# A change to a kernel

A Trainium2 kernel in Tile. Each change is traced through the code before it is run; then its result is given, and at the end why.

## The inputs

From the reference program:

~~~python
D_MODEL = 1024
BATCH = 1
SEQ = 256
DEPTH = 2
GRID_W = 64
CTX_LEN = 256
N_HEADS = 8
N_KV_HEADS = 2
HEAD_DIM = 128
Q_PER_KV = N_HEADS // N_KV_HEADS
ROPE_THETA = 10000.0
Q_BLOCK = 128
GLA_HEADS = 4
GLA_DK = D_MODEL // 2 // GLA_HEADS
GLA_DV = D_MODEL // GLA_HEADS
GLA_RANK = 16
GLA_TAU = 16.0
GLA_CHUNK = 64
CONV_CH = D_MODEL
CONV_WIDTH = 31
D_FF = -(-8 * D_MODEL // (3 * 256)) * 256
ALPHA = (2.0 * DEPTH) ** 0.25
BETA = (8.0 * DEPTH) ** -0.25
NORM_EPS = 1e-6
ATT_Q = N_HEADS * HEAD_DIM
ATT_KV = N_KV_HEADS * HEAD_DIM
GLA_K = GLA_HEADS * GLA_DK
GLA_V = GLA_HEADS * GLA_DV
N_BRANCH = 3
MEM_SPLITS = (ATT_KV, ATT_KV, GLA_K, GLA_V, 2 * GLA_RANK)
REST_SPLITS = (ATT_Q, GLA_K, GLA_V, 2 * CONV_CH, N_BRANCH * D_MODEL)
MEM_COLS = sum(MEM_SPLITS)
IN_COLS = MEM_COLS + sum(REST_SPLITS)
HEAD_DIM_2 = 64
FOX_HEADS = 4
NSA_HEADS = 8
NSA_KV_GROUPS = 2
DIL_HEADS = 4
MIX_WIDTH = (FOX_HEADS + NSA_HEADS + DIL_HEADS) * HEAD_DIM_2
ROPE_THETA_2 = 500000.0
def setup_inputs(seed=0):
    out = dict(first_inputs(seed))
    for name, value in second_inputs(seed + 1).items():
        if name != "x":
            out[name + "_2"] = value
    return out
def setup_inputs(seed=0):
    import zlib
    import numpy as np
    out = dict(_drawn_inputs(seed))
    spreads = {}
    factors = {'ctx': 3.836,
     'c_ctx': 3.323,
     'b_ada': 3.673,
     'q_norm': 39.428,
     'k_norm': 42.207,
     'gla_w_a2': 8.0,
     'gla_b_a': 5.391,
     'gla_norm': 60.843,
     'conv_b_dw': 8.0,
     'conv_ln_g': 31.841,
     'conv_ln_b': 28.435,
     'b_nsa_gate_2': 8.0,
     'cmp_pos_k_2': 4.086,
     'conv_b_2': 4.732}
    for name, (base, spread) in spreads.items():
        noise = np.random.default_rng([zlib.crc32(name.encode()), seed]).standard_normal(out[name].shape)
        drawn = base * np.exp(spread * noise) if base else spread * noise
        out[name] = jnp.asarray(drawn.astype(out[name].dtype))
    for name, factor in factors.items():
        out[name] = (out[name] * factor).astype(out[name].dtype)
    return out
~~~

## The kernel

This version passes the check below. Parts that the changes do not touch are left out, as marked.

~~~python
import math
from contextlib import ExitStack, contextmanager
import numpy as np
import concourse.bass as bass
import concourse.tile as tile
from concourse import mybir
F32 = mybir.dt.float32
F32R = mybir.dt.float32r
BF16 = mybir.dt.bfloat16
I32 = mybir.dt.int32
U8 = mybir.dt.uint8
AF = mybir.ActivationFunctionType
ALU = mybir.AluOpType
AX = mybir.AxisListType.X
PSUM = bass.MemoryType.PSUM
D = 1024
NEG = -1e30
EPS = 1e-6
N_PROJ2 = 2844
NROPE2 = 22
def together(**groups):
    return {t: g for g, tags in groups.items() for t in tags.split()}
SHARE = {
    'com': together(b4='tm bc qT sr x', th='th tg'),
    'mix': together(k2='kg vg kgT qgT mk', ch='a2 ga kw o z', gp='G p'),
    'ff': together(z='z tm'),
    'sec': together(h2='p pt qk zh zl'),
}
# ... lines 29 to 35 stand in the diff
    'mix': dict(k2=5, ch=4, lgh=2, lgl=2, st=4, gp=8, AT=3, qn=3, yc=9, mem=2, rtab=4),
    'ff': dict(z=11, zz=4, fth=4),
    'sec': dict(h2=22, proj=2, s2=4, s1=4, s1b=2, gx=2, lf=3, rp=4, vec2=2),
    'pg': dict(g=4),
    'pt': dict(t=4),
}
class Layout:
    def __init__(self):
        self.tiles, self.at = [], {}
    def add(self, name, w, nk, ncol):
        K, N = w.shape
        rows = []
        for c in range(0, N, ncol):
            row = []
            for k in range(0, K // 128, nk):
                t = w[k * 128:(k + nk) * 128, c:c + ncol]
                t = t.reshape(-1, 128, t.shape[1]).transpose(1, 0, 2)
                full = np.zeros((128, 2048), w.dtype)
                full[:, :t.shape[1] * t.shape[2]] = t.reshape(128, -1)
                row.append(len(self.tiles))
                self.tiles.append(full)
            rows.append(row)
        self.at[name] = rows
# ... lines 59 to 63 left out
    at = np.cumsum([0, 256, 256, 256, 4, 512, 128, 128, 128, 128, 128, 128, 24, 256, 256, 256])
# ... lines 65 to 67 left out
P2 = dict(nq=0, kc=512, ks=640, kw=768, dq=896, dk=1152, fq=1408, fk=1664, vs=1920, vw=2048, vc=2176, fv=2304,
# ... lines 69 to 91 left out
V2 = dict(an=0, fn=8, posk=16, posv=32, cw=48)
def constants():
# ... lines 94 to 114 left out
    at, parts, n = {}, [], 0
    for k, v in c.items():
        v = np.ascontiguousarray(np.broadcast_to(v, (128, v.shape[1])), dtype=np.float32)
        at[k] = (n, v.shape[1])
        parts.append(v)
        n += v.shape[1]
    return np.concatenate(parts, 1), at
LATER = 4000
class Core:
    def __init__(self, tc):
        self.tc, self.nc, self.n = tc, tc.nc, 0
    def tile(self, pool, shape, dt=F32, tag=None, bufs=None):
        self.n += 1
        kind = pool.name.rstrip('0123456789')
        tag = SHARE.get(kind, {}).get(tag, tag)
        n = bufs or BUFS[kind].get(tag, 1)
        return pool.tile(list(shape), dt, name=f"{tag}_{self.n}", tag=tag, bufs=n)
    @contextmanager
    def later(self, n):
        at = self.tc.cur_priority
# ... lines 135 to 137 left out
    def load(self, src, at=0, n=1024):
        raw = self.tile(self.W, [128, 1024], F32, 'raw')
# ... lines 140 to 147 left out
            hi = self.tile(self.W, [128, 1024], F32R, 'hi')
# ... lines 149 to 155 left out
        t.matmul(ps, a[0], b[0], start=first, stop=False)
        t.matmul(ps, a[0], b[1], start=False, stop=False)
        t.matmul(ps, a[1], b[0], start=False, stop=last)
    def gemm_f(self, ps, w, c0, X):
        for k, (hi, lo) in enumerate(w):
            self.mm3(ps, (hi[:, c0:c0 + 128], lo[:, c0:c0 + 128]), X(k), k == 0, k == len(w) - 1)
    def gemm_t(self, pss, X, tiles):
        k0 = 0
        for last, make in [(i == len(tiles) - 1, m) for i, m in enumerate(tiles)]:
            w = make()
            for t, ps in enumerate(pss):
                s = slice(t * 128, t * 128 + 128)
                for k, b in enumerate(w):
# ... lines 169 to 171 left out
    def small(self, fam, n=8):
        return self.tile(self.S, [128, 8], F32, 's_' + fam)[:, :n]
    def rsqrt(self, v, eps, fam, n=1):
        a, b = self.small(fam, n), self.small(fam, n)
        self.nc.vector.tensor_scalar(a, v, eps, None, op0=ALU.add)
        self.nc.gpsimd.tensor_tensor(b, a, self.mhalf[:, :n], op=ALU.pow)
        return b
    def stats(self, chunks, fam):
        st = self.tile(self.S, [128, 2, 6], F32, 'st_' + fam)
        for i, c in enumerate(chunks):
            self.nc.vector.bn_stats(st[:, i], c)
        mv = self.small(fam)
        self.nc.vector.bn_aggr(mv[:, :2], st[:, :len(chunks)])
        return mv
    def square_mean(self, mv, fam):
        m2 = self.small(fam, 1)
        self.nc.vector.scalar_tensor_tensor(m2, mv[:, 0:1], mv[:, 0:1], mv[:, 1:2], op0=ALU.mult, op1=ALU.add)
        return m2
    def halves(self, x):
        return [x[:, :512], x[:, 512:]]
    def pair(self):
        t = self.tile(self.A, [128, 2, 8, 256], F32R, 'b16')
        return t[:, 0], t[:, 1]
    def row_tile(self, r):
        b = self.tile(self.A, [128, D], F32, 'bc')
        self.nc.sync.dma_start(b, r.to_broadcast([128, D]))
        return b
    def split(self, shape, src, tag, scale=None, pool=None):
        pool = pool or self.P
        hi = self.tile(pool, shape, F32R, tag + 'h')
        lo = self.tile(pool, shape, F32R, tag + 'l')
        self.split_to(hi, lo, src, scale)
        return hi, lo
    def split_to(self, hi, lo, src, scale=None):
        if scale is None:
            self.nc.scalar.copy(hi, src)
            self.nc.vector.tensor_sub(lo, src, hi.bitcast(F32))
        else:
            self.nc.scalar.activation(hi, src, AF.Copy, scale=scale)
            self.nc.vector.scalar_tensor_tensor(lo, src, scale, hi.bitcast(F32), op0=ALU.mult, op1=ALU.subtract)
class Second(Core):
    def positions(self, pos):
        nc = self.nc
        pi = self.tile(self.S, [128, 2], I32, 'pi')
        with nc.allow_non_contiguous_dma(reason="256 positions"):
            nc.sync.dma_start(pi, pos.rearrange("o (t p) -> p (o t)", p=128))
        pf = self.tile(self.S, [128, 2], F32, 'pf')
        nc.vector.tensor_copy(pf, pi)
        ang = self.tile(self.S, [128, 2, 8], F32, 'ang')
        for t in range(2):
            nc.vector.tensor_scalar(ang[:, t], self.c('freq'), pf[:, t:t + 1], None, op0=ALU.mult)
        k = self.tile(self.S, [128, 2, 8], F32, 'angk')
        big = 1.5 * 2.0 ** 23
        nc.vector.tensor_scalar(k, ang, 1.0 / (2 * math.pi), big, op0=ALU.mult, op1=ALU.add)
        nc.vector.tensor_scalar(k, k, big, None, op0=ALU.subtract)
        rest = 2 * math.pi
        for bits in (8, 9, 10, 24):
            m, e = math.frexp(rest)
            part = math.ldexp(round(math.ldexp(m, bits)), e - bits)
            rest -= part
            nc.vector.scalar_tensor_tensor(ang, k, -part, ang, op0=ALU.mult, op1=ALU.add)
        lim = 3.1415925
        nc.vector.tensor_scalar(ang, ang, lim, -lim, op0=ALU.min, op1=ALU.max)
        self.cs2 = self.tile(self.S, [128, 2, 2, 8], F32, 'cs2')
        neg = self.tile(self.S, [128, 2, 8], F32, 'angn')
        nc.vector.scalar_tensor_tensor(neg, ang, -1.0, ang, op0=ALU.mult, op1=ALU.max)
        nc.vector.tensor_scalar(neg, neg, -1.0, math.pi / 2, op0=ALU.mult, op1=ALU.add)
        nc.scalar.activation(self.cs2[:, 0], neg, AF.Sin)
        nc.scalar.activation(self.cs2[:, 1], ang, AF.Sin)
    def consts2(self):
        nc = self.nc
        self.identb = self.tile(self.P, [128, 128], BF16, 'identb')
        nc.vector.tensor_copy(self.identb, self.c('ident'))
        self.cmb = []
        for t in range(2):
            b = self.tile(self.P, [128, 512], BF16, f'cmb{t}')
            nc.vector.tensor_copy(b, self.c(f'cm{t}'))
# ... lines 249 to 261 stand in the diff
            for t in range(2):
                for j in range(2):
                    k = kp * 2 + j
                    nc.tensor.transpose(ps[:, j, t * 128:t * 128 + 128], xn[t][:, k * 128:k * 128 + 128], self.ident)
            for j in range(2):
                k = kp * 2 + j
                self.split_to(hi[:, k], lo[:, k], ps[:, j], g[:, k:k + 1])
        return hi, lo
# ... lines 270 to 286 stand in the diff
        nc = self.nc
        src = lambda name, c=0, k=0: W[at[name][c][k]]
        v = self.vec2[l]
        rb = self.tile(self.P, [128, 28], F32, 'rowb')
        nc.sync.dma_start(rb, row[:, 2048:].to_broadcast([128, 28]))
        hT = self.rms_hT(X, v[:, V2['an']:V2['an'] + 8])
        xs = lambda k: (hT[0][:, k], hT[1][:, k])
        pr = [self.tile(self.P, [128, N_PROJ2], F32, 'proj', bufs=2) for _ in range(2)]
        for c in range(6):
            n = 512 if c < 5 else 284
            pss = [self.tile(self.PG, [128, 512], F32, 'g')[:, :n] for _ in range(2)]
            self.gemm_t(pss, xs, [lambda h=h: self.weights(src('in' if c < 5 else 'inr', c if c < 5 else 0, h), 4, n) for h in range(2)])
            for t in range(2):
                nc.scalar.copy(pr[t][:, c * 512:c * 512 + n], pss[t])
        self.rope(pr)
        oT = self.attend(l, pr, v, rb, src)
        xs = lambda k: (oT[0][:, k], oT[1][:, k])
        def out(c):
            ps = [self.tile(self.PG, [128, 512], F32, 'g') for _ in range(2)]
            self.gemm_t(ps, xs, [lambda h=h: self.weights(src('out', c, h), 4, 512) for h in range(2)])
            return ps
        self.add_rms(X, out, row[:, :D])
# ... lines 309 to 311 left out
        for f in range(11):
            cc = []
            for half in range(2):
                w = self.weights(src('up', 2 * f + half), 8, 256)
# ... lines 316 to 319 left out
                for m in range(2):
                    ft = half * 22 + f * 2 + m
                    nc.scalar.activation(c[:, m], ps[:, m], AF.Identity, bias=cw[:, ft, 3:4], scale=cw[:, ft, 2:3])
# ... lines 323 to 325 left out
                cc.append(c)
            t = self.tile(self.P, [128, 2, 256], F32, 's2')
            nc.scalar.activation(t, cc[0], AF.Tanh, scale=0.5)
            nc.vector.scalar_tensor_tensor(t, t, 1.0, cc[0], op0=ALU.add, op1=ALU.mult)
            nc.vector.tensor_mul(t, t, cc[1])
            h, lo = self.split([128, 2, 256], t, 'z', 0.5)
            zh.append(h)
            zl.append(lo)
        zs = lambda k: (zh[k // 2][:, k % 2], zl[k // 2][:, k % 2])
        def down(c):
            ps = [self.tile(self.PG, [128, 512], F32, 'g') for _ in range(2)]
            self.gemm_t(ps, zs, [lambda h=h: self.weights(src('down', c, h), 4 if h < 5 else 2, 512) for h in range(6)])
            return ps
        self.add_rms(X, down, row[:, D:2 * D])
    def rope(self, pr):
        nc = self.nc
        for t in range(2):
# ... lines 343 to 346 left out
            a, b, c, d = [self.tile(self.P, [128, NROPE2, 8], F32, 'rp') for _ in range(4)]
# ... lines 348 to 353 left out
    def softmax(self, ps, nh, nk, rs=None):
        nc = self.nc
        mx = self.small('a', nh)
        nc.vector.reduce_max(mx, ps, axis=AX)
        nc.vector.tensor_scalar(mx, mx, -0.125, None, op0=ALU.mult)
        p = self.tile(self.P, [128, 512], F32, 'p')[:, :nh * nk].rearrange("p (h k) -> p h k", h=nh)
        sm = self.small('a', nh)
        for h in range(nh):
            nc.scalar.activation(p[:, h], ps[:, h], AF.Exp, bias=mx[:, h:h + 1], scale=0.125, accum_out=sm[:, h:h + 1])
        rc = self.small('a', nh)
        nc.vector.reciprocal(rc, sm)
        if rs is not None:
# ... lines 366 to 368 left out
    def transposed(self, blocks, nq=128):
        nc = self.nc
        ps = self.tile(self.PT, [128, 512], F32, 't')
        for i, b in enumerate(blocks):
# ... lines 373 to 381 left out
    def compress(self, pr, v, src):
        nc = self.nc
        out = []
        for t, col in (('k', P2['kc']), ('v', P2['vc'])):
# ... lines 386 to 396 left out
            for l2 in range(2):
                s = slice(l2 * 64, l2 * 64 + 64)
# ... lines 399 to 411 left out
            part = self.tile(self.P, [128, 512], F32, 's2')[:, :256]
            nc.scalar.copy(part, ph)
            pt = self.tile(self.PT, [128, 512], F32, 't')[:, :64].rearrange("p (h n) -> p h n", h=2)
            for h in range(2):
                nc.tensor.matmul(pt[:, h], part[:, h * 128:h * 128 + 128], self.c('i4'), start=True, stop=True)
# ... lines 417 to 422 left out
            nc.scalar.activation(u, u, AF.Tanh, scale=math.sqrt(2.0 / math.pi))
# ... lines 424 to 426 left out
            if t == 'k':
# ... lines 428 to 434 left out
                out.append(kT)
            else:
# ... lines 437 to 448 left out
                out.append(vc)
        return out
    def heads4(self, kind, base, t, pr, qk, crow, hi, lo):
# ... lines 452 to 454 left out
        for par in range(2):
# ... lines 456 to 462 left out
            s = slice(64 * par, 64 * par + 64)
# ... lines 464 to 471 left out
            PS.append(self.softmax(ps, 2, nk))
# ... lines 473 to 475 left out
        for h in range(4):
            s = slice(64 * (h % 2), 64 * (h % 2) + 64)
# ... lines 478 to 480 left out
        ts = slice(t * 128, t * 128 + 128)
        self.split_to(hi[:, base:base + 2, ts], lo[:, base:base + 2, ts], po)
    def attend(self, l, pr, v, rb, src):
# ... lines 484 to 491 left out
        nc.scalar.activation(ga, ga, AF.Tanh, scale=0.5)
        nc.vector.tensor_scalar(ga, ga, 0.5, 0.5, op0=ALU.mult, op1=ALU.add)
        nc.scalar.activation(e, z, AF.Abs)
        nc.scalar.activation(e, e, AF.Exp, scale=-1.0)
        nc.scalar.activation(e, e, AF.Ln, bias=1.0)
        nc.vector.scalar_tensor_tensor(lf, z, 0.0, e, op0=ALU.min, op1=ALU.subtract)
# ... lines 498 to 522 left out
        hi, lo = self.pair()
# ... lines 524 to 528 left out
        for t in range(2):
            nk = 128 * (t + 1)
            sc = self.tile(self.P, [128, 8, 16], F32, 's1')
            for g in range(2):
                s = slice(64 * g, 64 * g + 64)
# ... lines 534 to 537 left out
            mx = self.small('a')
            nc.vector.reduce_max(mx, sc, axis=AX)
            nc.vector.tensor_sub(sc, sc, mx[:, :, None].to_broadcast([128, 8, 16]))
            nc.scalar.activation(sc, sc, AF.Exp, scale=0.125)
            nc.vector.tensor_mul(sc, sc, self.c('cmpm')[:, None, t * 16:t * 16 + 16].to_broadcast([128, 8, 16]))
            sm = self.small('a')
# ... lines 544 to 550 left out
            for w, (kn, gi) in enumerate((('ks', 1), ('kw', 2))):
                for g in range(2):
                    s = slice(64 * g, 64 * g + 64)
                    per = 4 // (t + 1)
                    Ps = []
                    for a in range(t + 1):
# ... lines 557 to 562 left out
                        Ps.append(self.softmax(ps, per, nk, ga[:, t, h0:h0 + per, gi]))
# ... lines 564 to 568 left out
            for g in range(2):
                s = slice(64 * g, 64 * g + 64)
                for w, vn in enumerate(('vs', 'vw')):
# ... lines 572 to 575 left out
            ts = slice(t * 128, t * 128 + 128)
# ... lines 577 to 579 left out
ALPHA = (2.0 * 2) ** 0.25
def lay_first(inp, l):
# ... lines 582 to 584 left out
    k, v, kg, vg, glr, q, qg, r, glu, gates = np.split(w, np.cumsum([256, 256, 512, 1024, 32, 1024, 512, 1024, 2048]), axis=1)
# ... lines 586 to 593 left out
    for i, n in enumerate(('att', 'gla', 'conv')):
        lay.add('g_' + n, gates[:, i * 1024:(i + 1) * 1024], 8, 256)
# ... lines 596 to 604 left out
    row = np.concatenate([inp[n][l] for n in ('ln1_g', 'ln1_b', 'ln2_g', 'ln2_b', 'q_norm', 'k_norm')] + [b[2], b[5]])
# ... lines 606 to 610 left out
V1 = dict(sh1=0, sc1=8, sh2=16, sc2=24, cw=32, cb=280, clg=288, clb=296, gn=304)
R1 = dict(ln1_g=0, ln1_b=1024, ln2_g=2048, ln2_b=3072, q_norm=4096, k_norm=4224, g1=4352, g2=5376)
def constants1():
# ... lines 614 to 618 left out
    half = 64
    inv = np.float32(10000.0) ** (-np.arange(0, half, 2, dtype=np.float32) / np.float32(half))
    ang = np.concatenate([(t // 64).astype(np.float32)[:, None] * inv, (t % 64).astype(np.float32)[:, None] * inv], -1)
    cos, sin = np.cos(ang), np.sin(ang)
    C = np.repeat(cos, 2, axis=1).reshape(2, 128, 128)
    S = (np.repeat(sin, 2, axis=1) * np.tile([-1.0, 1.0], 64)).reshape(2, 128, 128)
    rope = np.stack([C, S]).transpose(0, 2, 1, 3).reshape(2, 128, 256).astype(np.float32)
    at, parts, n = {}, [], 0
    for k, v in c.items():
        v = np.ascontiguousarray(v, dtype=np.float32)
        at[k] = (n, v.shape[1])
        parts.append(v)
# ... lines 631 to 649 left out
    return np.concatenate(parts, 1), at, u.transpose(0, 2, 1, 3).reshape(3, 128, 1024), lm.reshape(128, 896), rope
class First(Core):
    def conditions(self, cc):
        nc = self.nc
        a = self.tile(self.C, [128, 8, 2], F32, 'cc')
        t = self.tile(self.C, [128, 8, 2], F32, 'cct')
        self.cs = self.tile(self.C, [128, 8, 32], F32, 'cs')
        nc.sync.dma_start(a, cc)
        nc.vector.memset(self.cs, 0.0)
        nc.scalar.activation(t, a, AF.Tanh, scale=0.5)
        nc.vector.scalar_tensor_tensor(t, t, 1.0, a, op0=ALU.add, op1=ALU.mult)
        nc.vector.tensor_scalar(self.cs[:, :, 0:2], t, 0.5, None, op0=ALU.mult)
    def ada(self, L, which):
        nc = self.nc
        name = ('sh1', 'sc1', 'g1', 'sh2', 'sc2', 'g2')[which]
        if name[0] == 's':
            col = self.tile(self.C, [128, 8, 2], F32, 'mod')
# ... lines 667 to 672 left out
    def ada_half(self, L, which, name, c, col):
        nc = self.nc
        if True:
# ... lines 676 to 683 left out
            nc.scalar.copy(m, ps)
            if name[0] == 's':
                pc = self.tile(self.PG, [128, 512], F32, 'g')[:, :8].rearrange("p (j s) -> p j s", s=2)
                for j in range(4):
                    nc.tensor.matmul(pc[:, j], m[:, j * 128:j * 128 + 128], self.c1('sel2'), start=True, stop=True)
                b = L.v(name, 8)[:, c * 4:c * 4 + 4, None].to_broadcast([128, 4, 2])
                nc.vector.scalar_tensor_tensor(col[:, c * 4:c * 4 + 4], pc, 1.0 if name[:2] == 'sc' else 0.0, b, op0=ALU.add, op1=ALU.add)
            else:
                p2 = self.tile(self.PG, [128, 512], F32, 'g')[:2]
                nc.tensor.matmul(p2, self.c1('sel2'), m, start=True, stop=True)
                b = self.tile(self.B, [128, 512], F32, 'am')[:2]
                nc.sync.dma_start(b, L.row[:, R1[name] + c * 512:R1[name] + c * 512 + 512].to_broadcast([2, 512]))
                nc.vector.tensor_add(b, p2, b)
                nc.sync.dma_start(self.gates[L.l, which // 3, :, c * 512:c * 512 + 512], b)
    def fill(self, n):
        while n and self.rest:
            try:
                next(self.rest[0])
# ... lines 702 to 712 stand in the diff
    def to_hT(self, xn, s, sh, sc, hi, lo, c0):
        nc = self.nc
        for kp in range(4):
            ps = self.tile(self.PT, [128, 2, 256], F32, 't')
            h = self.tile(self.A, [128, 2, 256], F32, 'th')
            for j in range(2):
                k = kp * 2 + j
                for t in range(2):
                    nc.tensor.transpose(ps[:, j, t * 128:t * 128 + 128], xn[t][:, k * 128:k * 128 + 128], self.ident)
                b, a = sh[:, k, s:s + 1], sc[:, k, s:s + 1]
                if j:
                    nc.vector.tensor_scalar(h[:, j], ps[:, j], a, b, op0=ALU.mult, op1=ALU.add)
                else:
                    nc.scalar.activation(h[:, j], ps[:, j], AF.Identity, bias=b, scale=a)
            a = slice(kp * 2, kp * 2 + 2)
            self.split_to(hi[:, a, c0:c0 + 256], lo[:, a, c0:c0 + 256], h)
    def rows_in(self, src, tag='tm'):
        X = [self.tile(self.A, [128, D], F32, tag) for _ in range(2)]
        for t in range(2):
            self.nc.sync.dma_start(X[t], src[t])
        return X
    def post(self, streams, make, gates, lg, lb):
        nc = self.nc
# ... lines 736 to 756 stand in the diff
        for d in range(2):
            raw = self.load(u[d])
            r = self.tile(self.B, [128, 8, 128], F32R, f'U{d}')
            nc.scalar.copy(r, raw.rearrange("p (l n) -> p l n", l=8))
            self.U.append(r)
        self.us = []
        raw = self.load(u[2])
        for d in range(2):
            r = self.tile(self.B, [128, 128], F32R, f'us{d}')
            nc.scalar.copy(r, raw[:, d * 128:d * 128 + 128])
            self.us.append(r)
        self.one = self.tile(self.B, [128, 2], F32R, 'one')
        nc.scalar.activation(self.one, self.ident[:, 0:2], AF.Identity, bias=1.0, scale=0.0)
    def gla_gates(self, a2, glrT, t):
        nc = self.nc
        ps = self.tile(self.PT, [128, 512], F32, 't')
        nc.tensor.matmul(ps, glrT[:33, t * 128:t * 128 + 128], a2[:33], start=True, stop=True)
        a = self.tile(self.P, [128, 512], F32, 'ga')
        nc.scalar.activation(a, ps, AF.Abs)
        nc.scalar.activation(a, a, AF.Exp, scale=-1.0)
        nc.scalar.activation(a, a, AF.Ln, bias=1.0)
        nc.vector.scalar_tensor_tensor(a, ps, 0.0, a, op0=ALU.min, op1=ALU.subtract)
        return self.split([128, 512], a, 'lg', 1.0 / 16.0)
    def gla_state(self, lg, kg, vg):
        nc = self.nc
        ps = self.tile(self.PT, [128, 512], F32, 't')
        for d in range(2):
            s = slice(d * 256, d * 256 + 256)
            for i in range(2):
                nc.tensor.matmul(ps[:, s], self.us[d], lg[i][:, s], start=i == 0, stop=i == 1)
# ... lines 787 to 790 left out
        for c in range(4):
            for i in range(2):
                nc.tensor.matmul(pt[:, c], lg[i][:, c * 128:c * 128 + 128], self.one, start=i == 0, stop=i == 1)
        tot = self.tile(self.S, [128, 4, 2], F32, 'tot')
        nc.scalar.activation(tot, pt, AF.Exp)
        out = []
        for d in range(2):
# ... lines 798 to 800 left out
            out.append(p)
        return out, tot
    def decayed(self, s0, tot, d, ds):
        nc = self.nc
        s = self.tile(self.P, [128, 2, 256], F32, 'st')
        if s0 is None:
            nc.scalar.copy(s, ds)
        else:
            for h in range(2):
                nc.vector.scalar_tensor_tensor(s[:, h], s0[:, h], tot[:, 2 * d + h, 0:1], ds[:, h], op0=ALU.mult, op1=ALU.add)
        return s
    def gla_tile(self, lg, t, kT, qT, vg, S, L, sr, zg, hp):
        nc = self.nc
        ts = slice(t * 128, t * 128 + 128)
        G = []
        for h in range(2):
            k, q = kT[:, h, ts], qT[:, h, ts]
            gs = []
            for b in range(4):
                ps = self.tile(self.PT, [128, 4, 128], F32, 't')
                first = True
                for lv in (2 * b, 2 * b + 1):
                    for d in range(2):
                        for i in range(2):
                            w = lg[i][:, d * 256 + h * 128:d * 256 + h * 128 + 128]
# ... lines 826 to 846 left out
                gs.append(g)
            G.append(gs)
        AT = self.tile(self.P, [128, 2, 128], F32, 'AT')
        ps = self.tile(self.PT, [128, 512], F32, 't')[:, :256].rearrange("p (h n) -> p h n", h=2)
        for h in range(2):
            nc.tensor.matmul(ps[:, h], kT[:, h, ts], qT[:, h, ts], start=True, stop=True)
        nc.scalar.activation(AT, ps, AF.Copy, scale=2.0)
# ... lines 854 to 863 left out
        for h in range(2):
            terms = [(AT[:, h], vg[:, h * 256:h * 256 + 256])]
            if S[0] is not None:
                terms.append((G[h][3][:, 1], S[0][:, h]))
            if S[1] is not None:
                terms.append((G[h][3][:, 3], S[1][:, h]))
            for i, (a, b) in enumerate(terms):
                nc.tensor.matmul(po[:, h], a, b, start=i == 0, stop=i == len(terms) - 1)
        m2 = self.small('g')
        for h in range(2):
            mv = self.stats([po[:, h]], 'g')
            nc.vector.scalar_tensor_tensor(m2[:, h:h + 1], mv[:, 0:1], mv[:, 0:1], mv[:, 1:2], op0=ALU.mult, op1=ALU.add)
        r = self.rsqrt(m2[:, :2], EPS, 'g', 2)
        o = self.tile(self.P, [128, 512], F32, 'o')
        for h in range(2):
            nc.scalar.activation(o[:, h * 256:h * 256 + 256], po[:, h], AF.Copy, scale=r[:, h:h + 1])
# ... lines 880 to 886 left out
        a = slice(4 * hp, 4 * hp + 4)
        self.split_to(zg[0][:, a, ts], zg[1][:, a, ts], z, 0.5)
    def qk_norm(self, ps, nh, tab, t):
# ... lines 890 to 892 left out
        nc.scalar.activation(sq, v, AF.Square)
        ss = self.small('q', nh)
        nc.vector.reduce_sum(ss, sq, axis=AX)
        nc.vector.tensor_scalar(ss, ss, 1.0 / HD, None, op0=ALU.mult)
        r = self.rsqrt(ss, EPS, 'q', nh)
        xn = self.tile(self.P, [128, 512], F32, 'qn')[:, :nh * 128].rearrange("p (h d) -> p h d", d=128)
        nc.vector.tensor_mul(xn, v, r[:, :, None].to_broadcast([128, nh, 128]))
        if tab[0] == 'g':
            nc.vector.tensor_mul(xn, xn, tab[1][:, None, :].to_broadcast([128, nh, 128]))
            return xn
        TC, TS = tab[1][:, t], tab[2][:, t]
        nc.vector.tensor_mul(sq, xn, TC[:, None, :].to_broadcast([128, nh, 128]))
        b = self.tile(self.P, [128, 512], F32, 'qn')[:, :nh * 128].rearrange("p (h d) -> p h d", d=128)
        for e in range(2):
            nc.vector.tensor_mul(b[:, :, e::2], xn[:, :, 1 - e::2], TS[:, None, e::2].to_broadcast([128, nh, 64]))
        nc.vector.tensor_add(sq, sq, b)
        return sq
    def tables(self, L, rope=None):
        nc = self.nc
        out = []
        for n in ('q_norm', 'k_norm'):
            g = self.tile(self.P, [128, 128], F32, f'g_{n}')
            nc.sync.dma_start(g, L.row[:, R1[n]:R1[n] + 128].to_broadcast([128, 128]))
            if rope is None:
                out.append(('g', g))
                continue
            TC, TS = [self.tile(self.P, [128, 2, 128], F32, 'rtab') for _ in range(2)]
            for i, T in enumerate((TC, TS)):
# ... lines 921 to 924 left out
            out.append(('r', TC, TS))
# ... lines 926 to 929 left out
        ps = self.tile(self.PT, [128, 4, 128], F32, 't')[:, :nh]
# ... lines 931 to 933 left out
    def attention(self, qT, keys, vals, kvh, t, oT):
# ... lines 935 to 937 left out
        for h in range(4):
            ps = self.tile(self.PT, [128, 512], F32, 't')[:, :nk]
            for i, k in enumerate(keys):
                nc.tensor.matmul(ps[:, i * 256:i * 256 + 256], qT[:, h, t * 128:t * 128 + 128], k, start=True, stop=True)
            mx = self.small('a')
# ... lines 943 to 945 left out
            nc.scalar.activation(p, ps, AF.Exp, bias=mx[:, 1:2], scale=HD ** -0.5, accum_out=mx[:, 2:3])
            nc.vector.reciprocal(mx[:, 3:4], mx[:, 2:3])
            nc.vector.tensor_scalar(p, p, mx[:, 3:4], None, op0=ALU.mult)
            Ps.append(p)
# ... lines 950 to 960 left out
        a, ts = slice(4 * kvh, 4 * kvh + 4), slice(t * 128, t * 128 + 128)
# ... lines 962 to 969 left out
    def conv_out(self, L, co, hi, lo):
        nc = self.nc
        xn = []
        for t in range(2):
            pss = []
            for c in range(2):
# ... lines 976 to 978 left out
                pss.append(ps.rearrange("p j n -> p (j n)"))
            n = self.tile(self.A, [128, D], F32, 'tm')
            mv = self.stats(pss, 'c')
            r = self.rsqrt(mv[:, 1:2], 4 * EPS, 'c')
            for c in range(2):
                nc.vector.tensor_scalar(n[:, c * 512:c * 512 + 512], pss[c], mv[:, 0:1], r, op0=ALU.subtract, op1=ALU.mult)
            xn.append(n)
        for kp in range(4):
            ps = self.tile(self.PT, [128, 2, 256], F32, 't')
            u = self.tile(self.P, [128, 2, 256], F32, 'qn')
            th = self.tile(self.P, [128, 2, 256], F32, 'qn')
            for j in range(2):
                k = kp * 2 + j
                for t in range(2):
                    nc.tensor.transpose(ps[:, j, t * 128:t * 128 + 128], xn[t][:, k * 128:k * 128 + 128], self.ident)
                nc.scalar.activation(u[:, j], ps[:, j], AF.Identity, bias=L.v('clb', 8)[:, k:k + 1], scale=L.v('clg', 8)[:, k:k + 1])
            nc.scalar.activation(th, u, AF.Tanh, scale=0.5)
            nc.vector.scalar_tensor_tensor(u, th, 1.0, u, op0=ALU.add, op1=ALU.mult)
            a = slice(kp * 2, kp * 2 + 2)
            self.split_to(hi[:, a], lo[:, a], u, 0.5)
    def merge(self, L, name, z, hX, acc, parts=None):
        nc = self.nc
        tg = {}
        def gate(c):
            ps = self.gemm_f2(L.src('g_' + name, c), hX)
            tg[c] = self.tile(self.A, [128, 2, 256], F32, 'tg')
            nc.scalar.activation(tg[c], ps, AF.Tanh, scale=0.5)
        def out(c):
            ps = self.gemm_f2(L.src('o_' + name, c), lambda k: (z[0][:, k], z[1][:, k]))
            a, t, s = acc[0][:, 2 * c:2 * c + 2], tg.pop(c), slice(2 * c, 2 * c + 2)
# ... lines 1009 to 1013 left out
            if parts:
                self.split_to(parts[0][:, s], parts[1][:, s], a, 0.5)
        for c in range(4):
            gate(c)
        if parts:
            parts = parts[0]()
# ... lines 1020 to 1022 left out
    def gla_inputs(self, L, hp, hX, full):
# ... lines 1024 to 1030 left out
        pss = [self.tile(self.PG, [128, 512], F32, 'g') for _ in range(2)]
        self.gemm_t(pss, hX, [lambda h=h: self.weights(L.src('vg', hp, h), 4, 512) for h in range(2)])
        vg = []
        for t in range(2):
            v = self.tile(self.P, [128, 512], F32, 'vg')
            (nc.scalar.copy if t else nc.vector.tensor_copy)(v, pss[t])
            vg.append(v)
# ... lines 1038 to 1040 left out
        ps = self.tile(self.PT, [128, 2, 256], F32, 't')
# ... lines 1042 to 1045 left out
        ps = self.gemm_f2(L.src('qg', hp), hX)
        qgT = self.tile(self.P, [128, 2, 256], F32, 'qgT')
        nc.scalar.activation(qgT, ps, AF.Copy, scale=HD ** -0.5)
        sr = self.tile(self.A, [128, 4, 256], F32, 'sr')
        for c in range(2):
            ps = self.gemm_f2(L.src('r', 2 * hp + c), hX)
            th = self.tile(self.A, [128, 2, 256], F32, 'th')
            nc.scalar.activation(th, ps, AF.Tanh, scale=0.5)
            nc.vector.scalar_tensor_tensor(sr[:, 2 * c:2 * c + 2], th, 1.0, ps, op0=ALU.add, op1=ALU.mult)
# ... lines 1055 to 1057 left out
        ps = self.tile(self.PG, [128, 2, 256], F32, 'g')
# ... lines 1059 to 1061 left out
    def queries(self, L, kvh, hX, tabs):
        qT = self.tile(self.A, [128, 4, 256], F32, 'qT')
        pss = [self.tile(self.PG, [128, 512], F32, 'g') for _ in range(2)]
# ... lines 1065 to 1069 left out
    def gla_pair(self, L, s, hp, ins, glrT, zg):
# ... lines 1071 to 1074 left out
        lg = [self.gla_gates(a2, glrT, t) for t in range(2)]
        f0 = b0 = None
        if s == 0:
            f0, b0 = [self.tile(self.P, [128, 2, 256], F32, 'st') for _ in range(2)]
            for d, x in enumerate((f0, b0)):
                nc.sync.dma_start(x, self.ends[hp, d])
        ds0, tot0 = self.gla_state(lg[0], kg[:, 0], vg[0])
        f1 = self.decayed(f0, tot0, 0, ds0[0])
        if s == 1:
            keep = self.tile(self.P, [128, 2, 256], F32, 'st')
            nc.vector.tensor_copy(keep, ds0[1])
        ds1, tot1 = self.gla_state(lg[1], kg[:, 1], vg[1])
        b1 = self.decayed(b0, tot1, 1, ds1[1])
        if s == 1:
            end = self.decayed(f1, tot1, 0, ds1[0])
            nc.sync.dma_start(self.ends[hp, 0], end)
            for h in range(2):
                nc.vector.scalar_tensor_tensor(keep[:, h], b1[:, h], tot0[:, 2 + h, 0:1], keep[:, h], op0=ALU.mult, op1=ALU.add)
            nc.sync.dma_start(self.ends[hp, 1], keep)
        if zg is not None:
            for t in range(2):
                self.gla_tile(lg[t], t, *ins[2:4], vg[t], (f1 if t else f0, b0 if t else b1), L, ins[4], zg, hp)
                self.fill(2)
    def mixer(self, L, s, X, full=True, src=None, rope=None, hook=None):
        nc = self.nc
        hi, lo = self.pair()
        xn = []
        for t in range(2):
# ... lines 1103 to 1114 stand in the diff
            ys = []
            for c in range(4):
                ps = self.gemm_f2(L.src('glu', 2 * c + 1), hX)
                th = self.tile(self.A, [128, 2, 256], F32, 'th')
                nc.scalar.activation(th, ps, AF.Tanh, scale=0.5)
                ps = self.gemm_f2(L.src('glu', 2 * c), hX)
                for m in range(2):
                    y = self.tile(self.P, [128, 286], F32, 'yc')
                    nc.gpsimd.memset(y[:, 0:15], 0.0)
                    nc.gpsimd.memset(y[:, 271:286], 0.0)
                    nc.vector.scalar_tensor_tensor(y[:, 15:271], th[:, m], 1.0, ps[:, m], op0=ALU.add, op1=ALU.mult)
                    ys.append(y)
            co = []
            for i, y in enumerate(ys):
                co.append(self.tile(self.P, [128, 286], F32, 'yc')[:, :256])
                self.conv(L, y, co[i], i)
        w = self.weights(L.src('glr'), 8, 32)
        ps = self.tile(self.PG, [128, 512], F32, 'g')[:32, :256]
        for k, (a, b) in enumerate(w):
# ... lines 1134 to 1141 left out
        pss = [self.tile(self.PG, [128, 512], F32, 'g') for _ in range(2)]
# ... lines 1143 to 1154 left out
        qTs.append(self.queries(L, 1, hX, tabs))
# ... lines 1156 to 1160 left out
        if s == 0:
            m = [self.tile(self.P, [128, 2, 256], F32, 'mk') for _ in range(2)]
            for i in range(2):
                nc.sync.dma_start(m[i], self.memory[i])
            keys.append(m[0])
            vals += [m[1][:, t] for t in range(2)]
        for kvh, qT in enumerate(qTs):
            for t in range(2):
                self.attention(qT, [k[:, kvh] for k in keys], [v[:, kvh * 128:kvh * 128 + 128] for v in vals], kvh, t, oT)
        self.merge(L, 'att', oT, hX, acc)
        del oT
        cz = self.pair()
        self.conv_out(L, co, *cz)
        mh = []
        self.merge(L, 'conv', cz, hX, acc, [lambda: mh.append(self.pair()) or mh[0]])
        del cz
        if src is not None:
            X += self.rows_in(src, 'x')
        if hook:
            hook()
        def out(c):
            ps = [self.tile(self.PG, [128, 512], F32, 'g') for _ in range(2)]
# ... lines 1183 to 1189 stand in the diff
        if cn:
            hi, lo = [self.tile(self.A, [128, 8, 512], F32R, 'b16') for _ in range(2)]
        else:
            hi, lo = self.pair()
        if cn:
            self.to_hT(cn, 1, L.sh2, L.sc2, hi, lo, 0)
            cn.clear()
        xn = []
# ... lines 1198 to 1204 stand in the diff
        hX = lambda k: (hi[:, k], lo[:, k])
        banks = lambda e: self.tile(*((self.PT, [128, 512], F32, 't') if e else (self.PG, [128, 512], F32, 'g')))
        zs = []
        for f in range(11):
            pss = []
            for e in range(2):
                w = self.weights(L.src('up', 2 * f + e), 8, 256)
                if T == 256:
                    ps = banks(e)
                    p = [ps[:, :256], ps[:, 256:]]
                    pss.append([ps])
                else:
                    p = [banks(e) for _ in range(2)]
                    pss.append(p)
                for m in range(2):
                    self.gemm_f(p[m], w, m * 128, hX)
            z = self.tile(self.P, [128, 2 * T], F32, 'z')
            for i, (g, u) in enumerate(zip(*pss)):
                zz = z[:, i * 512:i * 512 + 512]
                th = self.tile(self.P, [128, 512], F32, 'fth')
                nc.scalar.activation(th, g, AF.Tanh, scale=0.5)
                nc.vector.scalar_tensor_tensor(th, th, 1.0, g, op0=ALU.add, op1=ALU.mult)
                nc.vector.tensor_mul(zz, th, u)
            zs.append(z)
        streams = [(0, X)]
        if cn is not None:
            C = self.rows_in(src, 'x')
            streams.insert(0, (1, C))
        def down(c):
            ps = [banks(c == 0) for _ in range(T // 128)]
            parts = {}
            def Z(k):
                if k // 2 not in parts:
                    hi, lo = [self.tile(self.P, [128, 2 * T], F32R, 'zz') for _ in range(2)]
                    self.split_to(hi, lo, zs[k // 2], 0.5)
                    parts[k // 2] = hi, lo
                return [a[:, k % 2 * T:(k % 2 + 1) * T] for a in parts[k // 2]]
# ... lines 1242 to 1248 stand in the diff
    def src(self, name, c=0, k=0):
        return self.W[self.at[name][c][k]]
    def r(self, name, n):
        return self.row[:, R1[name]:R1[name] + n]
    def v(self, name, n):
        return self.vec[:, V1[name]:V1[name] + n]
CST1, AT1, UMAT, LMASK, ROPE = constants1()
CST2, AT2 = constants()
LAYOUT = [{}, {}]
def arrays(inp):
    f = lambda n: np.ascontiguousarray(inp[n])
    out = {'x': f('x')[0], 'ctx': f('ctx')[0], 'pos': f('positions_2'), 'cst1': CST1, 'cst2': CST2, 'u': UMAT, 'lm': LMASK, 'rope': ROPE}
    out['cc'] = np.stack([columns(inp['c'][0]), columns(inp['c_ctx'])], -1)
    for l in range(2):
        lay, vec, row, a2 = lay_first(inp, l)
        out.update({f'w1{l}': np.stack(lay.tiles), f'vec1{l}': vec, f'row1{l}': row[None], f'a2{l}': a2})
        LAYOUT[0][l] = lay.at
        lay, vec, row = lay_second(inp, l)
# ... lines 1267 to 1271 left out
def build(tc, I, out):
    nc = tc.nc
    K = Kernel(tc)
    rows = lambda a: [a[t * 128:t * 128 + 128] for t in range(2)]
    left = lambda ends: dict(enumerate(ends))
    with ExitStack() as es:
        pool = lambda e, name, space=None: e.enter_context(tc.tile_pool(name=name, bufs=1, **({'space': space} if space else {})))
        K.W, K.C, K.S, K.A = [pool(es, n) for n in ('wts', 'cst', 'sml', 'com')]
        K.PG, K.PT = [pool(es, n, PSUM) for n in ('pg', 'pt')]
        dram = pool(es, 'dram', bass.MemoryType.DRAM)
        K.mhalf = K.tile(K.C, [128, 8], F32, 'mhalf')
        nc.vector.memset(K.mhalf, -0.5)
        K.gates = K.tile(dram, [2, 2, 2, D], F32, 'gates')
        K.memory = K.tile(dram, [2, 128, 2, 256], F32, 'memory')
        K.ends = K.tile(dram, [2, 2, 128, 2, 256], F32, 'ends')
        ctx1 = K.tile(dram, [256, D], F32, 'ctx1')
        ct = K.tile(K.C, list(CST1.shape), F32, 'cst1')
        nc.sync.dma_start(ct, I['cst1'])
        K.c1 = lambda n: ct[:, AT1[n][0]:AT1[n][0] + AT1[n][1]]
        K.ident = K.c1('ident')
        K.conditions(I['cc'])
        Ls = []
        for l in range(2):
            L = Layer1(l, I[f'w1{l}'], LAYOUT[0][l], I[f'row1{l}'])
            L.a2 = I[f'a2{l}']
            L.vec = K.tile(K.C, [128, I[f'vec1{l}'].shape[1]], F32, 'vec1')
            nc.sync.dma_start(L.vec, I[f'vec1{l}'])
            L.cb2 = K.tile(K.C, [128, 8], F32, 'cb2')
            nc.vector.tensor_scalar(L.cb2, L.v('cb', 8), 2.0, None, op0=ALU.mult)
            Ls.append(L)
        with ExitStack() as e1:
# ... lines 1303 to 1309 stand in the diff
            nc.vector.tensor_copy(K.lm, raw[:, :896])
# ... lines 1311 to 1318 stand in the diff
                    ends = K.mixer(L, 1, C, l == 0, rows(I['ctx']) if l == 0 else None)
                    if l == 0:
                        for t, e in enumerate(ends):
                            e()
                            nc.sync.dma_start(rows(ctx1)[t], C[t])
                        C.clear()
                        X += K.rows_in(rows(I['x']))
                        K.pend = left(K.mixer(L, 0, X, True, rows(I['x']), I['rope'], context))
                    else:
                        K.pend = left(K.mixer(L, 0, X, True, None, I['rope']))
                with ExitStack() as e2:
                    K.P = pool(e2, f'ff{l}')
                    if l == 0:
                        C, ec, ends = K.ffn(L, X, cn, rows(ctx1))
                        K.pend = left(ends)
                        for e in ec:
                            e()
                    else:
                        K.pend = left(K.ffn(L, X))
        with ExitStack() as e1:
            K.P = pool(e1, 'sec0')
            K.vec2 = []
            for l in range(2):
                K.vec2.append(K.tile(K.P, list(I[f'vec2{l}'].shape), F32, 'vec2'))
# ... lines 1343 to 1353 left out
def kernel(**inputs):
# ... lines 1355 to 1358 left out
    I = {k[3:-5]: nc.dram_tensor(k, v.shape, mybir.dt.from_np(v.dtype), kind="ExternalInput").ap() for k, v in ins.items()}
    out = nc.dram_tensor("out_0_dram", (256, D), F32, kind="ExternalOutput").ap()
# ... lines 1361 to 1363 left out
    return r.results[0]["out_0_dram"].reshape(1, 256, D)
~~~

## The check

Each version is built for the chip and then run in the instruction-level simulator with its race detector on. The run must end, and the outputs must be finite and agree with the reference within bounds. A version can fail by a data race, a semaphore race, a deadlock, NaN or inf, wrong values, a read of memory that it has not written, or a refusal by the build. The simulator fills memory that was never written with NaN and refuses most reads of bytes that still belong to an earlier tile. Tile gives a tile its slot at its first write; tiles of one tag take their slots in the order in which the code first writes them, while other ready work may be reordered; a deadlock over slots is found when the kernel is built.

## Change 1, to the kernel above

~~~diff
--- before.py
+++ after.py
@@ -29,7 +29,7 @@
 BUFS = {
     'wts': dict(raw=3, hi=3, lo=3),
     'cst': dict(mod=8, vec1=2, cb2=2),
-    'sml': dict(tot=4, **{f'{t}_{f}': n for t, n in (('s', 12), ('st', 3)) for f in 'ngqac'}),
+    'sml': dict(tot=4, **{f'{t}_{f}': n for t, n in (('s', 6), ('st', 2)) for f in 'n0 n1 m0 m1 g q c'.split()}, s_a=12),
     'com': dict(b16=2, b4=6, th=4),
     'dram': {},
     'first': {},
@@ -249,13 +249,19 @@
             self.cmb.append(b)
     def rms_hT(self, X, g):
         nc = self.nc
-        xn = []
+        xn = [self.tile(self.A, [128, D], F32, 'tm') for _ in X]
         for t, x in enumerate(X):
+            fam = f'n{t}'
             self.finish(t)
-            n = self.tile(self.A, [128, D], F32, 'tm')
-            r = self.rsqrt(self.square_mean(self.stats(self.halves(x), 'n'), 'n'), EPS, 'n')
-            nc.scalar.activation(n, x, AF.Copy, scale=r)
-            xn.append(n)
+            ms = self.small(fam, 1)
+            nc.scalar.activation(xn[t], x, AF.Square, scale=D ** -0.5, accum_out=ms)
+            r = self.rsqrt(ms, EPS, fam)
+            for c in range(2):
+                s = slice(c * 512, c * 512 + 512)
+                if t:
+                    nc.vector.tensor_scalar(xn[t][:, s], x[:, s], r, None, op0=ALU.mult)
+                else:
+                    nc.scalar.activation(xn[t][:, s], x[:, s], AF.Copy, scale=r)
         hi, lo = self.pair()
         for kp in range(4):
             ps = self.tile(self.PT, [128, 2, 256], F32, 't')
@@ -270,17 +276,17 @@
     def add_rms(self, X, make, row):
         nc = self.nc
         g = self.row_tile(row)
-        st = [self.tile(self.S, [128, 2, 6], F32, 'st_n') for _ in X]
+        ms = [self.tile(self.S, [128, 2], F32, f'ms{t}') for t in range(2)]
         y = [self.tile(self.A, [128, D], F32, 'tm') for _ in X]
         for c in range(2):
             s = slice(c * 512, c * 512 + 512)
             for t, ps in enumerate(make(c)):
-                nc.vector.bn_stats(st[t][:, c], ps)
+                nc.scalar.activation(y[t][:, s], ps, AF.Square, scale=D ** -0.5, accum_out=ms[t][:, c:c + 1])
                 nc.vector.tensor_mul(y[t][:, s], ps, g[:, s])
+                if c == 0:
+                    nc.vector.tensor_scalar(ms[t][:, 0:1], ms[t][:, 0:1], EPS, None, op0=ALU.add)
         def end(t):
-            mv = self.small('n')
-            nc.vector.bn_aggr(mv[:, :2], st[t])
-            r = self.rsqrt(self.square_mean(mv, 'n'), EPS, 'n')
+            r = self.rsqrt(ms[t][:, 1:2], ms[t][:, 0:1], f'n{t}')
             nc.vector.scalar_tensor_tensor(X[t], y[t], r, X[t], op0=ALU.mult, op1=ALU.add)
         self.pend = {t: (lambda t=t: end(t)) for t in range(2)}
     def layer(self, l, X, W, at, vec, row):
@@ -702,11 +708,20 @@
                 n -= 1
             except StopIteration:
                 self.rest.pop(0)
-    def ln(self, out, x, eps, fam='n'):
+    def ln(self, out, x, eps, t, fam='n'):
+        nc = self.nc
+        fam += str(t)
         mv = self.stats(self.halves(x), fam)
-        r, b = self.rsqrt(mv[:, 1:2], eps, fam), self.small(fam, 1)
-        self.nc.vector.scalar_tensor_tensor(b, mv[:, 0:1], -1.0, r, op0=ALU.mult, op1=ALU.mult)
-        self.nc.scalar.activation(out, x, AF.Identity, bias=b, scale=r)
+        r = self.rsqrt(mv[:, 1:2], eps, fam)
+        if t == 0:
+            b = self.small(fam, 1)
+            nc.vector.scalar_tensor_tensor(b, mv[:, 0:1], -1.0, r, op0=ALU.mult, op1=ALU.mult)
+        for c in range(2):
+            s = slice(c * 512, c * 512 + 512)
+            if t:
+                nc.vector.tensor_scalar(out[:, s], x[:, s], mv[:, 0:1], r, op0=ALU.subtract, op1=ALU.mult)
+            else:
+                nc.scalar.activation(out[:, s], x[:, s], AF.Identity, bias=b, scale=r)
     def finish(self, t):
         if t in self.pend:
             self.pend.pop(t)()
@@ -736,21 +751,32 @@
         X = [x for _, xs in streams for x in xs]
         gB = [self.row_tile(gates[st:st + 1]) for st, _ in streams]
         sts = [self.tile(self.S, [128, 2, 6], F32, 'pst', 4) for _ in X]
-        for c in range(2):
-            s = slice(c * 512, c * 512 + 512)
-            for i, (x, ps) in enumerate(zip(X, make(c))):
-                t = self.tile(self.A, [128, 512], F32, 'th')
-                nc.vector.tensor_mul(t, ps, gB[i // 2][:, s])
-                nc.vector.scalar_tensor_tensor(x[:, s], x[:, s], ALPHA, t, op0=ALU.mult, op1=ALU.add)
-                nc.vector.bn_stats(sts[i][:, c], x[:, s])
-        g, b = self.row_tile(lg), self.row_tile(lb)
-        def end(x, st):
-            mv = self.small('n')
-            nc.vector.bn_aggr(mv[:, :2], st)
-            r = self.rsqrt(mv[:, 1:2], EPS, 'n')
-            nc.vector.scalar_tensor_tensor(x, x, mv[:, 0:1], g, op0=ALU.subtract, op1=ALU.mult)
-            nc.vector.scalar_tensor_tensor(x, x, r, b, op0=ALU.mult, op1=ALU.add)
-        return [lambda x=x, st=st: end(x, st) for x, st in zip(X, sts)]
+        g, b = [], []
+        def part(i, c, ps):
+            s, x = slice(c * 512, c * 512 + 512), X[i]
+            t = self.tile(self.A, [128, 512], F32, 'th')
+            nc.vector.tensor_mul(t, ps, gB[i // 2][:, s])
+            nc.vector.scalar_tensor_tensor(x[:, s], x[:, s], ALPHA, t, op0=ALU.mult, op1=ALU.add)
+            nc.vector.bn_stats(sts[i][:, c], x[:, s])
+        for i, ps in enumerate(make(0)):
+            part(i, 0, ps)
+        parts = {i: (lambda i=i, ps=ps: part(i, 1, ps)) for i, ps in enumerate(make(1))}
+        def rest(i):
+            if i in parts:
+                parts.pop(i)()
+            if not g:
+                g.append(self.row_tile(lg))
+                b.append(self.row_tile(lb))
+        def end(i):
+            rest(i)
+            x, fam = X[i], f'm{i % 2}'
+            mv = self.small(fam)
+            nc.vector.bn_aggr(mv[:, :2], sts[i])
+            r = self.rsqrt(mv[:, 1:2], EPS, fam)
+            nc.vector.scalar_tensor_tensor(x, x, mv[:, 0:1], g[0], op0=ALU.subtract, op1=ALU.mult)
+            nc.vector.scalar_tensor_tensor(x, x, r, b[0], op0=ALU.mult, op1=ALU.add)
+        n = len(X)
+        return [[(lambda f=f, i=i: f(i)) for i in range(n)] for f in (rest, end)]
     def gla_consts(self, u):
         nc = self.nc
         self.U = []
@@ -1103,12 +1129,15 @@
             if s == 0:
                 self.finish(t)
             n = X[t] if s or src else self.tile(self.A, [128, D], F32, 'tm')
-            self.ln(n, X[t], EPS)
+            self.ln(n, X[t], EPS, t)
             xn.append(n)
         self.to_hT(xn, s, L.sh1, L.sc1, hi, lo, 0)
         del xn, n
         if s or src:
             X.clear()
+        for f in self.half:
+            f()
+        self.half = []
         hX = lambda k: (hi[:, k], lo[:, k])
         tabs = self.tables(L, rope)
         if full:
@@ -1183,7 +1212,7 @@
             self.gemm_t(ps, lambda k: (mh[0][0][:, k], mh[0][1][:, k]),
                         [lambda h=h: self.weights(L.src('out', c, h), 4, 512) for h in range(2)])
             return ps
-        return self.post([(s, X)], out, self.gates[L.l, 0], L.r('ln1_g', D), L.r('ln1_b', D))
+        return self.post([(s, X)], out, self.gates[L.l, 0], L.r('ln1_g', D), L.r('ln1_b', D))[1]
     def ffn(self, L, X, cn=None, src=None):
         nc = self.nc
         T = 512 if cn else 256
@@ -1198,7 +1227,7 @@
         for t in range(2):
             self.finish(t)
             n = self.tile(self.P, [128, D], F32, 'tm')
-            self.ln(n, X[t], EPS)
+            self.ln(n, X[t], EPS, t)
             xn.append(n)
         self.to_hT(xn, 0, L.sh2, L.sc2, hi, lo, T - 256)
         del xn, n
@@ -1242,7 +1271,10 @@
             self.gemm_t(ps, Z, [lambda h=h: self.weights(L.src('down', c, h), 4 if h < 5 else 2, 512) for h in range(6)])
             return ps
         ends = self.post(streams, down, self.gates[L.l, 1], L.r('ln2_g', D), L.r('ln2_b', D))
-        return (C, ends[:2], ends[2:]) if cn is not None else ends
+        if cn is None:
+            return ends[1]
+        self.half = ends[0][2:]
+        return C, ends[1][:2], ends[1][2:]
 class Layer1:
     def __init__(self, l, W, at, row):
         self.l, self.W, self.at, self.row = l, W, at, row
@@ -1303,7 +1335,7 @@
             K.B = pool(e1, 'first')
             K.lm = K.tile(K.B, [128, 896], U8, 'lm')
             K.rest = [K.ada(L, a) for L in Ls for a in range(6)]
-            K.pend = {}
+            K.pend, K.half = {}, []
             X, C, cn = [], K.rows_in(rows(I['ctx'])), []
             K.fill(4)
             raw = K.load(I['lm'], 0, 896)
@@ -1311,8 +1343,8 @@
             K.gla_consts(I['u'])
             def context():
                 cn.extend(K.rows_in(rows(ctx1)))
-                for c in cn:
-                    K.ln(c, c, EPS)
+                for t, c in enumerate(cn):
+                    K.ln(c, c, EPS, t)
             for l, L in enumerate(Ls):
                 with ExitStack() as e2:
                     K.P = pool(e2, f'mix{l}')
~~~

### Trace

1. Hunks in order.
- BUFS `'sml'`: families become n0, n1, m0, m1, g, q, c with 6 `s_` and 2 `st_` slots, plus `s_a=12`. The `'com'` line (`b4=6, th=4`) is context.
- `rms_hT`: statistics by ACT Square with `accum_out`; the scaling is split over ACT and DVE.
- `add_rms`: new `ms0`/`ms1` tiles, Square read from PSUM, EPS folded into column 0.
- `ln`: takes `t`, tile 1 on DVE.
- `post`: the second-half PSUM reads are deferred into `parts`; the `lg`/`lb` rows are loaded in `rest`; it returns two lists.
- `mixer`: passes `t`, runs `self.half` after `to_hT`, returns list `[1]`.
- `ffn`: passes `t`, stores `self.half = ends[0][2:]`.
- `build`: `K.half = []`, `context` passes `t`.

2. Small pool. Before: 5 × 12×32 for `s_` and, for n, g and c (48 bytes padded to 64), 3 × 3×64 for `st_`, together 2496 bytes. After: 7 × 6×32 + 12×32 for `s_` and, for n0, n1, g and c, 4 × 2×64 for `st_`, together 2240 bytes, plus two 8-byte `ms` tiles, each padded to 32. Growth is not a concern. Are the printed family names all covered? `small('a')`, `'g'`, `'q'`, stats `'c'`, `'g'`, and `n{t}`/`m{i%2}` all have keys. `st_a` no longer has one, and no printed line asks for it.

3. `rms_hT`. `xn[t]` gets the squares, then both halves are overwritten with x·r; r depends on `ms`, which the same Square writes. The scale D**-0.5 squared gives 1/1024 per element, so `ms` is the mean square. This replaces mean² + variance, the same quantity. The tiles are created before `finish`, but slots go by first write. With X (2), y (2) and row g (1) live, `xn[0]` takes the sixth b4 slot. `xn[1]` takes the slot of `y[0]`, which `end(0)` has finished with. It closes.

4. `add_rms`. Trip c=0: ACT writes `ms[t][:, 0:1]`, then DVE adds EPS to it. Trip c=1: ACT writes column 1. `rsqrt(ms[:,1:2], ms[:,0:1])` forms column 1 + column 0 through a [128,1] fp32 scalar, so mean square + EPS. Square writes `y[t][:, s]` first, and `tensor_mul` overwrites it. Both read one PSUM bank from ACT and DVE; the Trainium skill's PSUM page calls simultaneous reads of one bank × quadrant a collision, but both access the same `ps` tile and are serialised by the bank dependency tracking. Closed.

5. `ln`. t=0: b = -mean·r, Identity(x·r + b). t=1: (x - mean)·r. The values are equal, `b` exists only where it is used, and in-place halves are safe since the statistics read x first. Closed.

6. `post` from a mixer, one stream. `make(0)` takes two `'g'` banks and `make(1)` the other two, held until `end`. Before `finish` in `ffn`, `to_hT(cn, ...)` uses only `'t'` banks. b4 at that point: X 2, gB 1, cn 2, then `lg` as the sixth. `lb` waits for gB[0], freed by `part(1, 1)`, or for cn, freed by its transposes. Neither waits on `lb`. Closed.

7. `post` from `ffn` at l=0, PSUM. T = 512, so `down(0)` fills four `'t'` banks, and `banks(False)` for c=1 fills four `'g'` banks. `parts` holds all four. `ec` reads banks 0 and 1; banks 2 and 3 wait for `self.half`. In `mixer(L, 1, C, ...)` of l=1 the printed code before `for f in self.half` uses `to_hT`, which takes `'t'` banks. By bank count alone this closes.

8. The same call, SBUF slots of b4. `together(b4='tm bc qT sr x', ...)` puts rows tiles and `row_tile` tiles in one tag with 6 slots.
- X: two tiles, from `X += self.rows_in(src, 'x')` in the l=0 mixer.
- C: two tiles, from `C = self.rows_in(src, 'x')` in `ffn`.
- gB: two tiles, since `streams` has two entries.
That is 6 of 6. `xn` in `ffn` is in `self.P`, so it does not count, and `cn` was cleared after its last read.

9. Can the old order pass with that? The old code ran all eight part steps before `g, b = self.row_tile(lg), self.row_tile(lb)`, so gB[0] and gB[1] were both finished with. Four stream tiles plus g and b made 6.

10. The new order by hand, i = 0,1 for C and 2,3 for X. `for e in ec: e()` calls `end(0)`: `rest(0)` runs `part(0, 1)`, reading gB[0]. Then `g.append(self.row_tile(lg))` asks for a seventh tile and `b.append(self.row_tile(lb))` for an eighth. gB[0] is still needed by `part(1, 1)` in `end(1)`. That part does not need g, so a reordering scheduler can run it and give gB[0]'s slot to `lg`. This first wait closes if the reorder happens.

11. Which slot can `lb` get? Live now: C0, C1, X0, X1, `lg`, gB[1]. C0 and C1 need `b[0]` for their final instruction. X0 and X1 are read and written by later parts and ends. `lg` is needed by all ends. gB[1] is read by `part(2, 1)` and `part(3, 1)`, through `gB[i // 2]`. gB[1] is the first that could become free without `lb`.

12. Can `part(2, 1)` and `part(3, 1)` be brought forward? In the code they stand in `self.half`, after `self.to_hT(xn, s, ...)` of the l=1 context mixer. Each part first writes a `'th'` tile of `self.A`; `to_hT` writes four `'th'` tiles of the same pool and tag before them. Tiles of a tag are first written in code order, so the parts' tiles come after those of `to_hT`.

13. Do those four depend on `lb`? With s=1, `n = X[t]`, where X is C. `ln` reads C after `end(0)`/`end(1)`, whose last line is `scalar_tensor_tensor(x, x, r, b[0], ...)`. `to_hT` transposes that and writes `h` from it. The ring is therefore: `lb` load → slot of gB[1] → `part(3, 1)` → its `'th'` first write → `to_hT`'s `'th'` writes → `ln(C)` → `end(0)` → `lb` load. No edge is a matter of timing. The four `'th'` slots do not help, since the order of first writes is what holds.

14. Remaining places. `self.half` is empty on other mixer calls. In l=1, `ffn` has one stream and `ends[1]` matches `left`. `context` has two `cn` tiles, t = 0 and 1. Nothing further is found there.

15. Ranking. The value rewrites close. The certain fault is the b4 cycle in the two-stream `post`: 7 tiles must be live (C 2, X 2, gB[1], lg, lb) against 6 slots. It is met at build time, while slots are scheduled, before any simulated value exists. The forecast is a deadlock over slots.

Verdict before the run: it deadlocks (chance of passing: 4 in 100).

### Result

The version deadlocked.

~~~text
DeadlockException: Deadlock detected!
Tile b4_2172_12701 (needed by I-12702, InstDMACopy from kernel.py::197) is waiting for a slot of tag 'b4' of pool 'com' (bufs=6); all of that tag's slots are held by b4_1746_10116, b4_1747_10117, b4_2040_11911, b4_2041_11912, b4_2043_11917, b4_2171_12699.
Tile hi_2218_12905 (needed by I-12907, InstTensorCopy from kernel.py::150) is waiting for a slot of tag 'hi' of pool 'wts' (bufs=3); all of that tag's slots are held by hi_2203_12806, hi_2208_12840, hi_2211_12846.
Tile g_k_norm_2362_13498 (needed by I-13499, InstDMACopy from kernel.py::941) is waiting for a slot of tag 'g_k_norm' of pool 'mix1' (bufs=1); all of that tag's slots are held by g_k_norm_2201_12802.
Tile raw_2226_12945 (needed by I-12946, InstDMACopy from kernel.py::140) is waiting for a slot of tag 'raw' of pool 'wts' (bufs=3); all of that tag's slots are held by raw_2217_12903, raw_2220_12909, raw_2223_12939.
If the tiles on a line above must be live at the same time, raise bufs= for their tag or give some of them another tag.
  line 1393, in kernel: with tile.TileContext(nc, schedule_with_timeline_sim=True) as tc:
~~~

## Trying a fix

Steps 10 to 13 found it: `b4_2172` is `lb`; holders 1746/1747 are X, 2040/2041 C, 2043 gB[1], 2171 `lg`. A repair must free gB[1] before `lb`; reloading that row for `part(2, 1)`, after C's release, keeps both the deferral and the slot count.

~~~diff
--- before.py
+++ after.py
@@ -764,4 +764,7 @@
         def rest(i):
             if i in parts:
+                if i == 2:
+                    st = streams[1][0]
+                    gB[1] = self.row_tile(gates[st:st + 1])
                 parts.pop(i)()
             if not g:
~~~

The first gB[1] now ends at `part(3, 0)`, so `lg` and `lb` can take the slots of both gate rows. The reload waits only for a C tile, which `to_hT` frees without needing the reload; X, `lg`, `lb` and the row are then five of six. No SBUF is added. The remaining risk is a second deadlock in left-out lines, or a value fault that the build stop hid. Chance of passing: 82 in 100.

The patched version passed the check.

The run bears out that ending the first gB[1] tile at `part(3, 0)`, ahead of `lb`, breaks the ring; the patched version was not run on a chip. The patch cures the fault and keeps the deferral, at the cost of a second load of the gate row. The sentence "A repair must free gB[1] before `lb`" is too strong: a seventh slot, or another tag for `lb`, would also break the ring, though a seventh slot or a new tag needs another 4096 bytes per partition, and whether SBUF has them was not tested.

## Why change 1 failed

The deciding rule is the check's own: tiles of one tag are first written in code order, so a deferred part's `'th'` tile cannot overtake those of `to_hT`, however many `'th'` slots there are. Before the change, all part steps stood ahead of the `lg` and `lb` loads, so no reader of a gate row could wait behind them.

On a chip. The build stops while the instructions are being ordered, so no program exists and nothing reaches a chip.

The trace in hindsight. The forecast was right. Steps 10 to 13 decided it. The small-pool sums of step 2 hold on a recount: 5×12×32 + 3×3×64 = 2496 and 7×6×32 + 12×32 + 4×2×64 = 2240 bytes.

Step 3 is false in "row g (1) live": g's last read is the `tensor_mul` of c=1 in `add_rms`, before `end`, so its slot can free without `end(0)`. Its closure stands.

The failing run shows that the scheduler did not bring the deferred parts forward; that no order could do so rests on the ring. The value checks of steps 3 to 5 are supported by the patched version, which keeps those lines and passes. The trace named no second fault, and the passing run showed none.

To carry over. When a change defers the last readers of a pooled tile past later code, count the tag's live tiles at each first write of that tag in between. Then check whether anything that the deferred readers wait for depends on that write: their data, a slot, or, as here, earlier tiles of a tag that they first write.
